# Down projection, last two column blocks: seven-product units moved to even positions, with new staging places, form schedule and hand-back of the kept columns

A Trainium2 kernel in raw Bass, reviewed for correctness before it was run.

## The reference

~~~python
import math
import jax, jax.numpy as jnp
from jax import lax
import numpy as np
D_MODEL = 2048
BATCH = 1
SEQ = 256
DEPTH = 1
CHUNK = 64
D_MIX = D_MODEL
D_LRU = D_MIX // 2
N_LRU_HEADS = 8
LRU_HEAD_DIM = D_LRU // N_LRU_HEADS
D_SC = D_MIX - D_LRU
N_SC_GROUPS = 16
SC_GROUP_DIM = D_SC // N_SC_GROUPS
LRU_CONV_W = 4
SC_CONV_W = 3
RG_C = 8.0
D_FF = 5632
EPS = 1e-6
D_IN = 2 * D_LRU + 3 * D_SC
kernel_name = "hybrid_rglru_shortconv_macaron_block"
def rmsnorm(x, g):
    xf = x.astype(jnp.float32)
    y = xf * lax.rsqrt(jnp.mean(xf * xf, axis=-1, keepdims=True) + EPS)
    return (y * g.astype(jnp.float32)).astype(x.dtype)
def swiglu(x, w_gate, w_up, w_down):
    return (jax.nn.silu(x @ w_gate) * (x @ w_up)) @ w_down
def causal_dwconv(x, w, b=None):
    k_w = w.shape[0]
    s = x.shape[1]
    xp = jnp.pad(x, ((0, 0), (k_w - 1, 0), (0, 0)))
    y = xp[:, 0:s] * w[0]
    for k in range(1, k_w):
        y = y + xp[:, k:k + s] * w[k]
    if b is not None:
        y = y + b
    return y
def rg_lru(x, w_r, b_r, w_i, b_i, lam):
    bsz, s, _ = x.shape
    xh = x.reshape(bsz, s, N_LRU_HEADS, LRU_HEAD_DIM)
    r = jax.nn.sigmoid(jnp.einsum('bshd,hde->bshe', xh, w_r) + b_r).reshape(bsz, s, D_LRU)
    i = jax.nn.sigmoid(jnp.einsum('bshd,hde->bshe', xh, w_i) + b_i).reshape(bsz, s, D_LRU)
    log_a = -RG_C * r.astype(jnp.float32) * jax.nn.softplus(-lam.astype(jnp.float32))
    a = jnp.exp(log_a)
    mult = jnp.sqrt(-jnp.expm1(2.0 * log_a))
    b = mult * (i.astype(jnp.float32) * x.astype(jnp.float32))
    def combine(left, right):
        a_l, b_l = left
        a_r, b_r_ = right
        return a_l * a_r, a_r * b_l + b_r_
    _, h = lax.associative_scan(combine, (a, b), axis=1)
    return h.astype(x.dtype)
def setup_inputs(seed: int = 0) -> dict:
    key = jax.random.key(seed)
    ks = jax.random.split(key, 32)
    f32 = jnp.float32
    def nrm(k, shape, fan_in):
        return jax.random.normal(k, shape, f32) * (fan_in ** -0.5)
    def gain(k, shape):
        return 1.0 + 0.05 * jax.random.normal(k, shape, f32)
    L = DEPTH
    u = jax.random.uniform(ks[20], (L, D_LRU), f32, 0.9, 0.999)
    a0 = u ** (1.0 / RG_C)
    lam = jnp.log(a0) - jnp.log1p(-a0)
    return {
        "x": jax.random.normal(ks[0], (BATCH, SEQ, D_MODEL), f32),
        "ffn1_pre_g": gain(ks[1], (L, D_MODEL)),
        "ffn1_w_gate": nrm(ks[2], (L, D_MODEL, D_FF), D_MODEL),
        "ffn1_w_up": nrm(ks[3], (L, D_MODEL, D_FF), D_MODEL),
        "ffn1_w_down": nrm(ks[4], (L, D_FF, D_MODEL), D_FF),
        "ffn1_post_g": gain(ks[5], (L, D_MODEL)),
        "mix_pre_g": gain(ks[6], (L, D_MODEL)),
        "w_in": nrm(ks[7], (L, D_MODEL, D_IN), D_MODEL),
        "lru_conv_w": nrm(ks[8], (L, LRU_CONV_W, D_LRU), LRU_CONV_W),
        "lru_conv_b": 0.01 * jax.random.normal(ks[9], (L, D_LRU), f32),
        "lru_w_r": nrm(ks[10], (L, N_LRU_HEADS, LRU_HEAD_DIM, LRU_HEAD_DIM), LRU_HEAD_DIM),
        "lru_b_r": 0.01 * jax.random.normal(ks[11], (L, N_LRU_HEADS, LRU_HEAD_DIM), f32),
        "lru_w_i": nrm(ks[12], (L, N_LRU_HEADS, LRU_HEAD_DIM, LRU_HEAD_DIM), LRU_HEAD_DIM),
        "lru_b_i": 0.01 * jax.random.normal(ks[13], (L, N_LRU_HEADS, LRU_HEAD_DIM), f32),
        "lru_lambda": lam,
        "sc_conv_w": nrm(ks[14], (L, SC_CONV_W, D_SC), SC_CONV_W),
        "w_out": nrm(ks[15], (L, D_MIX, D_MODEL), D_MIX),
        "mix_post_g": gain(ks[16], (L, D_MODEL)),
        "ffn2_pre_g": gain(ks[17], (L, D_MODEL)),
        "ffn2_w_gate": nrm(ks[18], (L, D_MODEL, D_FF), D_MODEL),
        "ffn2_w_up": nrm(ks[19], (L, D_MODEL, D_FF), D_MODEL),
        "ffn2_w_down": nrm(ks[21], (L, D_FF, D_MODEL), D_FF),
        "ffn2_post_g": gain(ks[22], (L, D_MODEL)),
    }
def reference(x, ffn1_pre_g, ffn1_w_gate, ffn1_w_up, ffn1_w_down, ffn1_post_g,
              mix_pre_g, w_in, lru_conv_w, lru_conv_b, lru_w_r, lru_b_r, lru_w_i, lru_b_i,
              lru_lambda, sc_conv_w, w_out, mix_post_g,
              ffn2_pre_g, ffn2_w_gate, ffn2_w_up, ffn2_w_down, ffn2_post_g):
    h = x
    for l in range(DEPTH):
        f = swiglu(rmsnorm(h, ffn1_pre_g[l]), ffn1_w_gate[l], ffn1_w_up[l], ffn1_w_down[l])
        h = h + 0.5 * rmsnorm(f, ffn1_post_g[l])
        u = rmsnorm(h, mix_pre_g[l])
        z = u @ w_in[l]
        o = np.cumsum([0, D_LRU, D_LRU, D_SC, D_SC, D_SC]).tolist()
        lru_x = z[..., o[0]:o[1]]
        lru_gate = z[..., o[1]:o[2]]
        sc_b = z[..., o[2]:o[3]]
        sc_c = z[..., o[3]:o[4]]
        sc_x = z[..., o[4]:o[5]]
        xc = causal_dwconv(lru_x, lru_conv_w[l], lru_conv_b[l])
        y_lru = rg_lru(xc, lru_w_r[l], lru_b_r[l], lru_w_i[l], lru_b_i[l], lru_lambda[l])
        y_lru = y_lru * jax.nn.gelu(lru_gate)
        y_sc = sc_b * causal_dwconv(sc_c * sc_x, sc_conv_w[l])
        y = jnp.concatenate([y_lru, y_sc], axis=-1) @ w_out[l]
        h = h + rmsnorm(y, mix_post_g[l])
        f = swiglu(rmsnorm(h, ffn2_pre_g[l]), ffn2_w_gate[l], ffn2_w_up[l], ffn2_w_down[l])
        h = h + 0.5 * rmsnorm(f, ffn2_post_g[l])
    return h
_drawn_inputs = setup_inputs
def setup_inputs(seed=0):
    import zlib
    import numpy as np
    out = dict(_drawn_inputs(seed))
    spreads = {}
    factors = {'lru_conv_b': 3.309, 'lru_b_r': 64.0, 'lru_b_i': 52.549, 'ffn2_post_g': 3.577}
    for name, (base, spread) in spreads.items():
        noise = np.random.default_rng([zlib.crc32(name.encode()), seed]).standard_normal(out[name].shape)
        drawn = base * np.exp(spread * noise) if base else spread * noise
        out[name] = __import__('jax').numpy.asarray(drawn.astype(out[name].dtype))
    for name, factor in factors.items():
        out[name] = (out[name] * factor).astype(out[name].dtype)
    return out
~~~

## The kernel before

This version passed the check below.

Parts that the change does not touch are left out, as marked.

~~~python
import concourse.bass as bass
from concourse import mybir
from contextlib import ExitStack
P = 128
TOK = 2
W = 512
GK = 2
SLOTS = 4
EPS = 1e-6
def hybrid_block_kernel(nc, x, f1_pre, f1_wg, f1_wu, f1_wd, f1_post, mix_pre, w_in, conv_w, conv_b,
                        w_r, b_r, w_i, b_i, lam, sc_w, w_out, mix_post, f2_pre, f2_wg, f2_wu, f2_wd,
                        f2_post, out):
    f32, f32r = mybir.dt.float32, mybir.dt.float32r
    ALU, ACT, AX = mybir.AluOpType, mybir.ActivationFunctionType, mybir.AxisListType
    ds = bass.ds
    D, F = f1_wg.shape[1], f1_wg.shape[2]
    DIN = w_in.shape[2]
    DL = lam.shape[1]
    HEADS = w_r.shape[1]
    TAPS_A, TAPS_B = conv_w.shape[1], sc_w.shape[1]
    T = TOK * P
    KD, KF = D // P, F // P
    MC = W // P
    NC = D // W
    FC = F // W
    JC = DL // W
    GP, GF = KD // GK, KF // GK
# ... lines 28 to 60 left out
    PAIRS = (FC - 1) // 2
    HALVES = 2 * PAIRS
    UNITS = HALVES * GP
    SEVEN = (0, 2, 4, 6)
    NS = len(SEVEN)
# ... lines 66 to 68 left out
    FORM, n_forms = {}, 0
    for p in range(GP):
        for name in (("D1", "S1", "S2", "S4") if p in SEVEN else ("D2", "D1")):
            FORM[p, name] = n_forms
            n_forms += 1
    FORM_END = n_forms
    FORM[0, "D2"] = n_forms
    n_forms += 1
    FORMS = [slice(FORM[p, name], FORM_END, 6) for p, name in ((0, "D1"), (1, "D1"), (1, "D2"), (0, "S1"), (0, "S2"), (0, "S4"))]
    FORMS.insert(1, slice(FORM[0, "D2"], n_forms))
    NF = len(FORMS)
    ROUNDS = TOK + 2 * TOK * PAIRS
    EVAC = 7
    assert FC == 2 * PAIRS + 1 and SEVEN == (0, 2, 4, 6) and NS % 2 == 0
    DU = GF - SLOTS
    DS = tuple(range(1, DU - 2, 2))
    ND = len(DS)
    N1, N5, N6, N7, N2, N4, N3, N8 = range(8)
    S1, S2, S4, D1 = range(4)
    assert GF == 22 and NC == 4 and ND == 8 and DS[-1] == DU - 3
    def lin(q, a, b):
        it, c = q
        return a * c + b if isinstance(it, int) else it * (2 * a) + (a * c + b)
    def rows(w):
        return w[0].rearrange("(k p) n -> p k n", p=P)
    ffn_w = {0: (rows(f1_wg), rows(f1_wu), rows(f1_wd)), 1: (rows(f2_wg), rows(f2_wu), rows(f2_wd))}
    w_in_v, w_out_v = rows(w_in), rows(w_out)
    x_v, out_v = rows(x), rows(out)
    keep = nc.dram_tensor("resid_keep", [P, TOK, D], f32, kind="Internal").ap()
    ctx = ExitStack()
    with ctx:
        def sb(name, shape, dt=f32):
            return ctx.enter_context(nc.sbuf_tensor(name, shape, dt))
        def sem(name):
            return ctx.enter_context(nc.semaphore(name))
        ring_at = (nc.sbuf_base + 31) // 32 * 32
        raw = sb("raw", [P, SLOTS, GK, W])
        w_hi = sb("w_hi", [P, SLOTS, GK, W], f32r)
        w_lo = sb("w_lo", [P, SLOTS, GK, W], f32r)
        xT_hi = sb("xT_hi", [P, KD, T], f32r)
        xT_lo = sb("xT_lo", [P, KD, T], f32r)
        resid = sb("resid", [P, TOK, D])
        gpost = sb("gpost", [P, D])
        act_g = sb("act_g", [P, TOK, W])
# ... lines 113 to 115 left out
        NB = 2 * KD + (TAPS_A + 4 + TAPS_B) * HEADS
# ... lines 117 to 139 left out
        hT_hi, hT_lo, o = hT_all[:, 0], hT_all[:, 1], o // 2
        hT32, _ = at("hT32", [P, KF, T], o)
        xf, o = at("xf", [P, n_forms, 2, P], 0, f32r)
        xf32, _ = at("xf32", [P, n_forms, 2, P], 0)
# ... lines 144 to 146 left out
        act_x, o = at("act_x", [P, TOK, W], o)
        assert o <= 4 * KF * T
        def over(name, shape, dt, place):
            return nc.alloc_sbuf_tensor_at(name, shape, dt, offset=place)
        ring = 4 * SLOTS * GK * W
        resid_at = ring_at + 3 * ring + 2 * 4 * KD * T
        u_raw = [over(f"u_raw{n}", [P, 2, 4, W], f32, a) for n, a in enumerate((ring_at, resid_at))]
        u_lo = [over(f"u_lo{n}", [P, 2, 4, W], f32r, a) for n, a in enumerate((ring_at, resid_at))]
        u_hi = [over(f"u_hi{n}", [P, 2, 4, W], f32r, a) for n, a in enumerate((ring_at + 2 * ring, ring_at + ring))]
        t_hi = over("t_hi", [P, 3, W], f32r, resid_at + 4 * TOK * D)
        xT_at, gpost_at = ring_at + 3 * ring, resid_at + 4 * TOK * D
        xg = over("xg", [P, ND, 4, 2, P], f32r, xT_at)
        xg32 = over("xg32", [P, ND, 4, 2, P], f32, xT_at)
        unit_size = 4 * 4 * W
        d_places = [(resid_at, ring_at + ring), (ring_at, ring_at + 2 * ring),
                    (resid_at + unit_size, ring_at + ring + unit_size), (ring_at + unit_size, ring_at + 2 * ring + unit_size),
                    (xT_at, xT_at + unit_size), (xT_at + 2 * unit_size, xT_at + 3 * unit_size)]
        d_raw = [over(f"d_raw{n}", [P, 4, W], f32, a) for n, (a, _) in enumerate(d_places)]
        d_lo = [over(f"d_lo{n}", [P, 4, W], f32r, a) for n, (a, _) in enumerate(d_places)]
        d_hi = [over(f"d_hi{n}", [P, 4, W], f32r, a) for n, (_, a) in enumerate(d_places)]
        form_tmp = over("form_tmp", [P, 2, ND, P], f32, resid_at + unit_size)
        rest_of = over("rest_of", [P, TOK, 2, W], f32, region_at)
        dsum = over("dsum", [P, 3, W], f32, gpost_at)
        dsum_lo = over("dsum_lo", [P, 3, W], f32r, gpost_at)
        dsum_hi = over("dsum_hi", [P, 3, W], f32r, gpost_at + 4 * 3 * W)
        def d_place(p):
            return p % 4 if p < DU - 2 else p - (DU - 6)
        def kept(c):
            return (hid, hid_x)[c]
        def unit(ring_of, p):
            return ring_of[p % 4 // 2][:, p % 2]
        def half(q):
# ... lines 179 to 198 left out
        ps = ctx.enter_context(nc.psum_tensor("ps", [P, 8 * W], f32))
        XP, HD = 4, 6
        def bank(n, width=W, start=0):
            if isinstance(n, int):
                return ps[:, n * W + start:n * W + start + width]
            return ps[:, ds(n * W + start, width)]
        def columns(n, width=W):
            return slice(n * width, n * width + width) if isinstance(n, int) else ds(n * width, width)
        def part(t):
# ... lines 208 to 264 left out
        act_ready = sem("act_ready")
        pair_hid = sem("pair_hid")
        hT_out = sem("hT_out")
        x32_done = sem("x32_done")
        form_sum, form_hi, form_lo = sem("form_sum"), sem("form_hi"), sem("form_lo")
        resid_kept, resid_back = sem("resid_kept"), sem("resid_back")
        d_full = [sem(f"d_full{n}") for n in range(4)]
        d_hi_done, d_lo_done, d_used = sem("d_hi_done"), sem("d_lo_done"), sem("d_used")
        d_pair, d_sums = sem("d_pair"), sem("d_sums")
        dsum_hi_done, dsum_lo_done = sem("dsum_hi_done"), sem("dsum_lo_done")
        d_form, d_form_hi, d_form_lo = sem("d_form"), sem("d_form_hi"), sem("d_form_lo")
        n1_done, n1_out = sem("n1_done"), sem("n1_out")
        n6_done, n7_done = sem("n6_done"), sem("n7_done")
        rest_ready = sem("rest_ready")
        rest_added = sem("rest_added")
        def seven(q, p):
            return p in SEVEN and (q[1] > 0 or p > 0)
        def d_loaded(f, p):
            return 16 * (f * len(range(p % 4, DU, 4)) + p // 4 + 1)
        def d_count(f, p):
            return DU * f + p + 1
        def ds_count(f, p):
            return ND * f + DS.index(p) + 1
        def unit_count(f, q, p):
            return lin(q, GP, UNITS * f + p + 1)
        def seven_count(f, q, n):
            return lin(q, NS, NS * HALVES * f + n + 1 - (f + 1))
        def sums_count(f, q, n):
            return lin(q, 2 * NS, 2 * (NS * HALVES * f + n + 1 - (f + 1)))
        def raw_count(f, q, p):
            per = 32 if p in SEVEN else 16
# ... lines 296 to 302 left out
        BLOCKS = [(0, 0), (0, 1), (1, 0), (1, 1), (0, 2), (0, 3), (1, 2), (1, 3)]
        NBLK = len(BLOCKS)
        CONV_W, CONV_B, B_R, B_I, LAM, SC_W = (
            3 * KD + HEADS * n for n in (0, TAPS_A, TAPS_A + 1, TAPS_A + 2, TAPS_A + 3, TAPS_A + 4))
        HI_FIRST = ("split:0 hi:0 split:1 hi:1 split:2 split:3 hi:2 hi:3 split:4 hi:4 split:5 hi:5 "
                    "split:6 split:7 hi:6 hi:7")
        LO_FIRST = HI_FIRST.replace("hi", "lo")
        HI = ("square:0 split:0 hi:0 split:1 split:2 square:1 hi:1 split:3 hi:2 hi:3 split:4 hi:4 "
              "split:5 hi:5 split:6 split:7 hi:6 hi:7")
        LO = ("post:0 update:0 update:1 split:0 lo:0 split:1 post:1 split:2 update:2 lo:1 update:3 "
              "lo:2 update:4 lo:3 bank:0 update:5 split:4 lo:4 bank:1 update:6 lo:5 split:6 "
              "update:7 split:7 lo:6 lo:7")
        LO_REST = LO.replace("post:0", "rest:0 post:0").replace("split:1", "rest:1 split:1")
        POOL_SPLITS = ((), (3, 5), (3, 5))
        def order(steps):
            return [(what, int(n)) for what, n in (step.split(":") for step in steps.split())]
        PHASE = ("up1", "in", "up2")
        Z = [(kind, jc) for kinds in (("gate", "lru"), ("c", "x", "b")) for jc in range(JC) for kind in kinds]
        Z_COL = {kind: n * DL for n, kind in enumerate(("lru", "gate", "b", "c", "x"))}
        NZ = len(Z)
        Z_SCALE = {(q + 1, 3 if q else 5): q for q in range(NZ)}
        Z_TAKE = {(q + 2, 0): q for q in range(NZ - 1)}
# ... lines 325 to 327 left out
        Y_PART = {(6, 6): 0, (8, 0): 1, (8, 5): 2, (NZ, 5): 3}
        block = ctx.enter_context(nc.Block())
        @block.sync
        def _(sync):
# ... lines 332 to 352 left out
            def ffn(f):
                up, down = starts[f"up{f + 1}"], starts[f"down{f + 1}"]
                w_gate, w_up, w_down = ffn_w[f]
                for j in range(GP):
                    load_chunk(Place(up), w_gate, 0, [j])
                    for k in (X_LOADS[j] if f == 0 else ()):
                        t, c = BLOCKS[k]
                        sync.dma_start(resid[:, t, columns(c)], x_v[:, t, columns(c)]).then_inc(x_in[k], 16)
                if f == 0:
                    load_small_b()
                for j in range(GP):
                    load_chunk(Place(up + GP), w_up, 0, [j])
                    if f == 1 and j == 3:
                        sync.wait_ge(resid_new, 2 * NBLK)
                        sync.dma_start(keep, resid[:]).then_inc(resid_kept, 16)
                load_half(f, w_gate, (0, 0))
                with sync.Fori(0, PAIRS - 1) as it:
# ... lines 370 to 372 left out
                for j in range(GF):
                    if j == 0:
                        sync.wait_ge(unit_used, unit_count(f, (0, HALVES - 1), 4))
                    if j == 2:
                        sync.wait_ge(unit_used, unit_count(f, (0, HALVES - 1), 5))
                    load_chunk(Place(down), w_down, 0, [j])
                    if j == 5:
                        sync.wait_ge(unit_used, unit_count(f, (0, HALVES - 1), 7))
                        load_gain((f1_post, f2_post)[f])
                pl = Place(down + GF)
                load_chunk(pl, w_down, 1, range(GF))
                for p in range(DU):
                    if p % 2 and p < 4:
                        sync.wait_ge(lo_ready, pl.count(GF - 4 + p))
                    elif p == 2:
                        sync.wait_ge(d_form, 8 * (f + 1))
                    elif p >= 4:
                        sync.wait_ge(d_used, d_count(f, p - 4))
                    sync.dma_start(d_raw[d_place(p)].rearrange("p (k n) c -> p k (n c)", k=GK),
                                   w_down[:, GK * p:GK * p + GK, 2 * W:4 * W]).then_inc(d_full[p % 4], 16)
                last = Place(down + 2 * GF)
                for j in range(2 * SLOTS):
                    if j == 2:
                        sync.wait_ge(d_used, d_count(f, DS[-1]))
                    if j < SLOTS:
                        sync.dma_start(raw[:, last.slot(j)], w_down[:, GK * (DU + j):GK * (DU + j) + GK, columns(2)]
                                       ).then_inc(raw_full[last.slot(j)], 16)
                    else:
                        load(last, j, w_down[:, GK * (DU + j - SLOTS):GK * (DU + j - SLOTS) + GK, columns(3)])
                    if j == SLOTS - 1:
                        load_gain((f1_post, f2_post)[f], 2 * W)
                        for t in range(TOK):
                            sync.dma_start(resid[:, t], keep[:, t] if f else x_v[:, t]).then_inc(resid_back, 16)
            def load_half(f, w, q):
                it, c = q
                for p in range(GP):
                    if q[1] == 0 and p < 4:
                        old = Place(starts[f"up{f + 1}"])
                        if p < 2:
                            sync.wait_ge(lo_ready, old.count(2 * GP - 3 + 2 * p))
                        elif p == 2:
                            sync.wait_ge(blk_sq, NBLK * (2 * f + 1))
                            if f:
# ... lines 416 to 437 left out
            X_LOADS = ((0, 1), (2,), (3,), (4, 5, 6, 7), (), (), (), ())
            ffn(0)
            for q, (kind, jc) in enumerate(Z):
                if q == 1:
                    sync.wait_ge(fg_done, TOK * NC)
                    load_gain(mix_post)
                    sync.wait_ge(w_used, starts["in"])
# ... lines 445 to 451 left out
            for n in range(TOK * NC):
                t, c = n // NC, n % NC
                sync.wait_ge(resid_new, 2 * NBLK + n + 1)
                sync.dma_start(out_v[:, t, columns(c)], resid[:, t, columns(c)]).then_inc(stored, 16)
            sync.wait_ge(stored, 16 * TOK * NC)
        @block.gpsimd
# ... lines 458 to 525 left out
        def _(act):
            sc = nc.scalar
            act.dma_start(small_a[:], f1_pre[0].rearrange("(k p) -> k p", p=P)).then_inc(small_a_in, 16)
            act.wait_ge(pool_set, 1)
            sc.activation(act_g[:, 0, 0:1], power[:, 0:1], ACT.Copy).then_inc(table_in, 1)
            act.wait_ge(table_in, 1)
            def split(pl, j):
                s = pl.slot(j)
                act.wait_ge(raw_full[s], pl.loaded(j))
                if not pl.first(j):
                    act.wait_ge(w_used, pl.freed(j))
                sc.copy(w_hi[:, s], raw[:, s]).then_inc(hi_ready, 1)
            def bank_square(n, t, out=act_g):
                sc.activation(out[:, t], bank(n * 2 + t), ACT.Square,
# ... lines 540 to 576 left out
            def hidden_copy(f, r, src, first, t):
                act.wait_ge(hid_xp, r)
                tiles = slice(first, first + MC) if isinstance(first, int) else ds(first, MC)
                sc.copy(hT32[:, tiles, part(t)], bank(src).rearrange("p (m q) -> p m q", q=P)).then_inc(hT_out, 1)
            def pair_copy(f, q, n, src=XB):
                t, k = n // 2, n % 2
# ... lines 583 to 589 left out
            def form_hi_of(f, *ns):
                for n in ns:
                    act.wait_ge(form_sum, NF * f + n + 1)
                    sc.copy(xf[:, FORMS[n], 0], xf32[:, FORMS[n], 1]).then_inc(form_hi, 1)
            FORMS_AT = {GP + 5: (0, 1), GP + 6: (2,), GP + 7: (3,)}
            def first_chunks(f):
                pl = Place(starts[f"up{f + 1}"])
                for j in range(GP, 2 * GP):
                    if j < GP + 4:
                        block_squares(2 * f, j - GP)
                    if f == 0 and j == GP + 6:
                        act.wait_ge(lam_neg, 1)
                        sc.activation(soft[:, 1], soft[:, 0], ACT.Sigmoid).then_inc(lam_sig, 1)
                    split(pl, j)
                    form_hi_of(f, *FORMS_AT.get(j, ()))
# ... lines 605 to 608 left out
                for t in range(TOK):
                    sc.activation(act_g[:, t], bank(t), ACT.Silu, scale=rstd[:, 1, t:t + 1]).then_inc(silu_done, 1)
                half_hi(f, (0, 0), 1)
            def half_hi(f, q, p):
# ... lines 613 to 615 left out
                if seven(q, p):
                    act.wait_ge(pair_sum[SEVEN.index(p) % 2], pair_count(f, q, SEVEN.index(p)))
                sc.copy(unit(u_hi, p), unit(u_raw, p)).then_inc(unit_hi, 1)
            def sums_hi(f, q, p):
                n = SEVEN.index(p)
                if q[1] or n > 1:
                    act.wait_ge(unit_used, seven_used(f, q, n, 1))
                act.wait_ge(sums_done, sums_count(f, q, n))
                sc.copy(t_hi[:], tsum[:, (q[1] * NS + n) % 2]).then_inc(t_hi_done, 1)
            def m1_copy(f, q):
                it, c = q
# ... lines 627 to 631 left out
                else:
                    act.wait_ge(hid_xp, lin(q, TOK, ROUNDS * f))
                sc.copy(product(q, 0), bank(M1)).then_inc(m1_out, 1)
            def half_copy(f, q, n):
                if q[1] == 0 and n < TOK:
# ... lines 637 to 671 left out
            def hidden_hi(f, b):
                r = ROUNDS * f + (TOK if b == 0 else TOK + 2 * TOK * ((b + 1) // 2))
                act.wait_ge(hT_out, r)
                tiles = slice(MC * b, MC * b + MC)
                sc.copy(hT_hi[:, tiles], hT32[:, tiles]).then_inc(hT_hi_done, 1)
            def summed_chunks(g0, n_groups, hook):
                with act.Fori(0, NC - 1) as it:
# ... lines 679 to 685 left out
            def ffn(f):
# ... lines 687 to 694 left out
                for j in range(GF):
                    if j == 0:
                        act.wait_ge(unit_used, unit_count(f, (0, HALVES - 1), 6))
                    if j == 2:
                        act.wait_ge(unit_used, unit_count(f, (0, HALVES - 1), 7))
                    if j == GP:
                        for n in range(2 * TOK):
                            pair_copy(f, (0, HALVES), n, M5 + n)
                    split(Place(down), j)
                    if j % 2 == 0 and j // 2 + 2 < FC:
                        hidden_hi(f, j // 2 + 2)
                for j in range(GF):
                    if j == GP:
                        act.wait_ge(w_used, Place(down).count(GF - 1))
                        for t in range(TOK):
                            bank_square(0, t, kept(0))
                    split(Place(down + GF), j)
                    if 3 <= j < 11 and j % 2:
                        form_hi_of_down(f, (j - 3) // 2)
                down_hi(f, 0)
                down_hi(f, 1)
                act.wait_ge(w_used, Place(down + GF).count(GF - 1))
                for t in range(TOK):
                    bank_square(1, t, kept(1))
                for p in DS:
                    down_hi(f, p + 1)
                    down_sums_hi(f, p)
                    down_hi(f, p + 2)
                    if p == DS[-1]:
                        act.wait_ge(n1_done, f + 1)
                        sc.copy(rest_of[:, 0, 0], bank(N1)).then_inc(n1_out, 1)
                last = Place(down + 2 * GF)
                for j in range(2 * SLOTS):
                    split(last, j)
                for t in range(TOK):
                    act.wait_ge(rest_added, 2 * TOK * f + t + 1)
                    bank_square(2, t)
            def form_hi_of_down(f, n):
                act.wait_ge(d_form, 8 * f + 2 * n + 2)
                sc.copy(xg[:, :, n, 0], xg32[:, :, n, 1]).then_inc(d_form_hi, 1)
            def down_hi(f, p):
                n = d_place(p)
                act.wait_ge(d_full[p % 4], d_loaded(f, p))
                if p < 4:
                    old = Place(starts[f"down{f + 1}"] + GF)
                    act.wait_ge(w_used, old.count(GF - 3 + p // 2 * 2))
                elif p == DU - 1:
                    act.wait_ge(d_used, d_count(f, DS[-1]))
                if p in DS:
                    act.wait_ge(d_pair, ds_count(f, p))
                sc.copy(d_hi[n][:], d_raw[n][:]).then_inc(d_hi_done, 1)
            def down_sums_hi(f, p):
                act.wait_ge(d_sums, 2 * ds_count(f, p))
                if p > DS[0]:
                    act.wait_ge(d_used, d_count(f, p - 2))
                sc.copy(dsum_hi[:], dsum[:]).then_inc(dsum_hi_done, 1)
            def z_scale(q):
                act.wait_ge(w_used, starts["in"] + GP * (q + 1))
                if q:
                    act.wait_ge(z_xp, q)
                else:
                    act.wait_ge(rstd_pre, 2)
                for t in range(TOK):
                    sc.activation(hid[:, t], bank(2 * (q % 2) + t), ACT.Copy, scale=rstd[:, 1, t:t + 1]
                                  ).then_inc(z_out, 1)
            def z_take(q):
# ... lines 761 to 764 left out
                for h in range(2):
                    src = bank(XP + h).rearrange("p (m q) -> p m q", q=T)
                    dst = slice(2 * h, 2 * h + 2)
                    if kind == "gate":
                        sc.activation(gl[jc][:, dst], src, ACT.Gelu_apprx_tanh).then_inc(z_taken, 1)
                    elif kind == "lru":
                        sc.copy(xpad[:, dst, pad:], src).then_inc(z_taken, 1)
                    else:
                        sc.copy(cc[:, dst], src).then_inc(z_taken, 1)
            def gates(jc, what, ms):
                for m in ms:
# ... lines 776 to 783 left out
                    elif what == "exp":
                        act.wait_ge(head_sig, hd + 1)
                        sc.activation(aa[:, m], rr[:, m], ACT.Exp, scale=sp8n[:, hd:hd + 1]).then_inc(a_done, 1)
                    else:
                        act.wait_ge(a_done, hd + 1)
                        sc.activation(rr[:, m], rr[:, m], ACT.Tanh, scale=sp4[:, hd:hd + 1]).then_inc(tanh_done, 1)
                if what == "root":
                    act.wait_ge(tanh_done, MC * (jc + 1))
                    sc.activation(bb[:], rr[:], ACT.Sqrt).then_inc(sqrt_done, 1)
            GATES = {}
            for jc in range(JC):
# ... lines 795 to 801 left out
            def mixer_steps(q, j):
# ... lines 803 to 810 left out
                if (q, j) in Y_PART:
                    n = Y_PART[q, j]
                    act.wait_ge(y_ready, n + 1)
                    sc.copy(hT_hi[:, MC * n:MC * n + MC, :], yy[:]).then_inc(y_hi, 1)
            ffn(0)
            hand_over(1)
# ... lines 817 to 828 left out
        def _(dve):
            ve = nc.vector
            steps = [0]
            def chain(ins):
                steps[0] += 1
                ins.then_inc(step, 1)
                dve.wait_ge(step, steps[0])
            def split(pl, j):
                s = pl.slot(j)
                dve.wait_ge(hi_ready, pl.count(j))
                ve.tensor_tensor(w_lo[:, s], raw[:, s], w_hi[:, s].bitcast(f32), ALU.subtract
                                 ).then_inc(lo_ready, 1)
            def gain_bank(d, n, t):
                dve.wait_ge(sq_done, n * TOK + (TOK * NC * d + t + 1))
                dve.wait_ge(gpost_in, 16 * ((1, 3, 4)[d] + (d != 1 and n >= 2)))
                out = kept(n)[:, t] if d != 1 and n < 2 else bank(n * 2 + t)
                ve.tensor_tensor(out, bank(n * 2 + t), gpost[:, columns(n)], ALU.mult).then_inc(fg_done, 1)
            def post_norm(d, t):
                k = 1 if d == 1 else 4
                dve.wait_ge(sq_done, TOK * NC * d + TOK * (NC - 1) + t + 1)
                ve.reduce_sum(tot[:, 0, t:t + 1], sums[:, 0, t], axis=AX.X).then_inc(tot_post, 1)
                dve.wait_ge(tot_post, TOK * d + t + 1)
                ve.tensor_scalar(mean[:, 0, t:t + 1], tot[:, 0, t:t + 1], k / D, k * EPS, ALU.mult, ALU.add
                                 ).then_inc(mean_post, 1)
            def update(d, n, t, c):
                dve.wait_ge(rstd_post, TOK * d + t + 1)
                if d != 1:
                    dve.wait_ge(resid_back, 32 * (d // 2 + 1))
                dve.wait_ge(fg_done, TOK * NC * d + TOK * c + t + 1)
                ve.scalar_tensor_tensor(out=resid[:, t, columns(c)], in0=kept(c)[:, t] if d != 1 and c < 2 else bank(2 * c + t),
                                        scalar=rstd[:, 0, t:t + 1], in1=resid[:, t, columns(c)],
                                        op0=ALU.mult, op1=ALU.add).then_inc(resid_new, 1)
            def block_lo(r, k):
                t, c = BLOCKS[k]
                dve.wait_ge(blk_hi, NBLK * r + k + 1)
                for m in range(MC):
                    f = MC * c + m
                    ins = ve.scalar_tensor_tensor(out=xT_lo[:, f, part(t)], in0=bank(2 * c + t, P, m * P),
                                                  scalar=cst[:, r * KD + f:r * KD + f + 1],
                                                  in1=xT_hi[:, f, part(t)].bitcast(f32),
                                                  op0=ALU.mult, op1=ALU.subtract)
                ins.then_inc(blk_lo, 1)
            def hand_over(r):
                pl = Place(starts[PHASE[r]])
                for what, n in order((LO_FIRST, LO_REST, LO)[r]):
                    if what == "split":
                        if n - 1 in POOL_SPLITS[r]:
                            dve.wait_ge(lo_ready, pl.count(n - 1))
                        split(pl, n)
                    elif what == "lo":
                        block_lo(r, n)
                    elif what == "post":
# ... lines 881 to 915 left out
            FORMS_AT = {GP + 5: (0, 1), GP + 6: (2,), GP + 7: (3,)}
# ... lines 917 to 925 left out
            def half_lo(f, q, p):
                dve.wait_ge(unit_hi, unit_count(f, q, p))
                if seven(q, p):
                    dve.wait_ge(sums_done, sums_count(f, q, SEVEN.index(p)))
                ve.tensor_tensor(unit(u_lo, p), unit(u_raw, p), unit(u_hi, p).bitcast(f32), ALU.subtract
                                 ).then_inc(unit_lo, 1)
# ... lines 932 to 1013 left out
            def ffn(f):
# ... lines 1015 to 1029 left out
                for j in range(GF):
                    if j == 0:
                        bank_sums(f, last, range(2))
                    if j == 1:
                        bank_sums(f, last, range(2, EVAC))
                    if j == 2:
                        pair_hidden(f, last, 0)
                        pair_hidden(f, last, 1)
                    split(Place(down), j)
                    if j % 2 == 0 and j // 2 + 2 < FC:
                        hidden_lo(f, j // 2 + 2)
                for j in range(GF):
                    if j == GP + 2:
                        for t in range(TOK):
                            gain_bank(2 * f, 0, t)
                    split(Place(down + GF), j)
                    if 2 <= j < 10:
                        down_form(f, j - 2)
                    elif 12 <= j < 16:
                        down_form_lo(f, j - 12)
                down_lo(f, 0)
                down_pair(f, DS[0])
                for t in range(TOK):
                    gain_bank(2 * f, 1, t)
                for p in DS:
                    down_sums(f, p)
                    down_lo(f, p)
                    down_sums_lo(f, p)
                    down_lo(f, p + 1)
                    if p < DS[-1]:
                        down_pair(f, p + 2)
                down_rest(f)
                down_lo(f, DU - 1)
                last = Place(down + 2 * GF)
                for j in range(2 * SLOTS):
                    split(last, j)
                for t in range(TOK):
                    add_rest(f, t, 2)
                for t in range(TOK):
                    gain_bank(2 * f, 2, t)
            def down_form(f, n):
                def tile(k, t):
                    first = GK * DS[0] + k
                    return hT_all[:, :, first:first + 2 * GK * (ND - 1) + 1:2 * GK, part(t)].bitcast(f32)
                if n:
                    dve.wait_ge(d_form, 8 * f + n)
                if n % 2:
                    ins = ve.tensor_tensor(xg32[:, :, n // 2, 1], form_tmp[:, 0], form_tmp[:, 1], ALU.add)
                elif n // 2 == S1:
                    ins = ve.tensor_tensor(form_tmp[:], tile(1, 1), tile(0, 1), ALU.add)
                elif n // 2 == S2:
                    ins = ve.tensor_tensor(form_tmp[:], form_tmp[:], tile(1, 0), ALU.subtract)
                elif n // 2 == S4:
                    ins = ve.tensor_tensor(form_tmp[:], tile(0, 0), form_tmp[:], ALU.subtract)
                else:
                    ins = ve.tensor_tensor(form_tmp[:], tile(1, 0), tile(1, 1), ALU.subtract)
                ins.then_inc(d_form, 1)
            def down_form_lo(f, n):
                dve.wait_ge(d_form_hi, 4 * f + n + 1)
                ve.tensor_tensor(xg[:, :, n, 1], xg32[:, :, n, 1], xg[:, :, n, 0].bitcast(f32), ALU.subtract
                                 ).then_inc(d_form_lo, 1)
            def down_lo(f, p):
                n = d_place(p)
                dve.wait_ge(d_hi_done, d_count(f, p))
                if p in DS:
                    dve.wait_ge(d_sums, 2 * ds_count(f, p))
                ve.tensor_tensor(d_lo[n][:], d_raw[n][:], d_hi[n][:].bitcast(f32), ALU.subtract).then_inc(d_lo_done, 1)
            def down_pair(f, p):
                b = d_raw[d_place(p)]
                dve.wait_ge(d_full[p % 4], d_loaded(f, p))
                ve.tensor_tensor(b[:, B12], b[:, B11], b[:, B12], ALU.add).then_inc(d_pair, 1)
            def down_sums(f, p):
                b = d_raw[d_place(p)]
                dve.wait_ge(d_pair, ds_count(f, p))
                if p > DS[0]:
                    dve.wait_ge(d_used, d_count(f, p - 2))
                else:
                    dve.wait_ge(fg_done, TOK * NC * 2 * f + 2 * TOK)
                ve.tensor_tensor(dsum[:, U2], b[:, B12], b[:, B22], ALU.subtract).then_inc(d_sums, 1)
                dve.wait_ge(d_sums, 2 * ds_count(f, p) - 1)
# ... lines 1110 to 1114 left out
            def down_rest(f):
                n11, n12, n21, n22 = (rest_of[:, t, n] for t in range(TOK) for n in range(2))
                dve.wait_ge(n1_out, f + 1)
                dve.wait_ge(n6_done, f + 1)
                ve.tensor_tensor(n12, bank(N6), n11, ALU.add).then_inc(rest_ready, 1)
                dve.wait_ge(n7_done, f + 1)
                dve.wait_ge(rest_ready, 4 * f + 1)
                ve.tensor_tensor(n21, n12, bank(N7), ALU.subtract).then_inc(rest_ready, 1)
                ve.tensor_tensor(n12, bank(N5), n12, ALU.subtract).then_inc(rest_ready, 1)
                dve.wait_ge(rest_ready, 4 * f + 2)
                ve.tensor_tensor(n22, bank(N5), n21, ALU.subtract).then_inc(rest_ready, 1)
            def add_rest(f, t, c):
                pl = Place(starts[f"down{f + 1}"] + 2 * GF)
                dve.wait_ge(rest_ready, 4 * (f + 1))
                if c == 2:
                    dve.wait_ge(w_used, pl.count(SLOTS - 1))
                elif t == 0:
                    dve.wait_ge(tok0_done, (2 + NC) * f + 2)
                else:
                    dve.wait_ge(w_used, pl.count(2 * SLOTS - 1))
                ve.tensor_tensor(bank(2 * c + t), bank(2 * c + t), rest_of[:, t, c - 2], ALU.add).then_inc(rest_added, 1)
            def softplus(what):
                s, q, neg, w, w2 = (soft[:, n] for n in range(5))
# ... lines 1138 to 1175 left out
            def lru_conv(jc, m):
                hd = jc * MC + m
                dve.wait_ge(z_taken, 2 * Z.index(("lru", jc)) + 2)
                if jc:
                    dve.wait_ge(head_mm, MC * jc)
# ... lines 1181 to 1217 left out
            def short_conv(jc, m):
                ft = jc * MC + m
                dve.wait_ge(z_taken, 2 * Z.index(("x", jc)) + 2)
                dve.wait_ge(y_ready, 2 + jc)
                conv(yc, m, pad + 1 - TAPS_B, TAPS_B, SC_W + ft, None)
            LRU_CONV = {(Z.index(("lru", jc)) + 2, 1 + m): (jc, m) for jc in range(JC) for m in range(MC)}
            LRU = {(5, 0): (0, "ix"),
# ... lines 1225 to 1227 left out
            SHORT = {(7, 7): ((0, 0),), (8, 0): ((0, 1),), (8, 1): ((0, 2),), (8, 2): ((0, 3),),
# ... lines 1229 to 1268 left out
        def _(pe):
# ... lines 1270 to 1474 left out
            def down_unit(f, p):
# ... lines 1476 to 1479 left out
                def plain(n, x1, b1, x2, b2):
                    three(bank(n), x1, *b1, p == 0, False)
                    return three(bank(n), x2, *b2, False, False)
                pe.wait_ge(d_lo_done, d_count(f, p))
                if p not in DS:
                    plain(N8, a21, b12, a22, b22)
                    plain(N2, a11, b11, a12, b21)
                    plain(N3, a11, b12, a12, b22)
                    plain(N4, a21, b11, a22, b21).then_inc(d_used, 1)
                    return
                first = p == DS[0]
# ... lines 1491 to 1494 left out
                if first:
                    pe.wait_ge(fg_done, TOK * NC * 2 * f + TOK)
                last = three(bank(N1), a11, *b11, first, end)
                if end:
                    last.then_inc(n1_done, 1)
                three(bank(N2), a12, *b21, False, False)
                if first:
# ... lines 1502 to 1504 left out
                if first:
                    pe.wait_ge(fg_done, TOK * NC * 2 * f + 2 * TOK)
                pe.wait_ge(dsum_lo_done, ds_count(f, p))
                last = three(bank(N6), form(S2), *sum_of(U2), first, end)
# ... lines 1509 to 1511 left out
                if end:
                    last.then_inc(n7_done, 1)
                three(bank(N4), a22, *sum_of(V4), False, False).then_inc(d_used, 1)
            def down_last(f, pl, r):
                for j in range(SLOTS):
# ... lines 1517 to 1552 left out
            HEADS_AT = {(Z.index(("lru", jc)) + dq, j): (jc, ms) for jc in range(JC)
# ... lines 1554 to 1585 left out
_INS = ["x", "ffn1_pre_g", "ffn1_w_gate", "ffn1_w_up", "ffn1_w_down", "ffn1_post_g", "mix_pre_g", "w_in",
        "lru_conv_w", "lru_conv_b", "lru_w_r", "lru_b_r", "lru_w_i", "lru_b_i", "lru_lambda", "sc_conv_w",
        "w_out", "mix_post_g", "ffn2_pre_g", "ffn2_w_gate", "ffn2_w_up", "ffn2_w_down", "ffn2_post_g"]
def kernel(**inputs):
# ... lines 1590 to 1595 left out
    for name in _INS:
        a = _np.ascontiguousarray(inputs[name])
        arrays[f"in_{name}"] = a
        args.append(nc.dram_tensor(f"in_{name}", a.shape, _mybir.dt.from_np(a.dtype), kind="ExternalInput").ap())
    shape = tuple(inputs["x"].shape)
    args.append(nc.dram_tensor("out_0", shape, _mybir.dt.float32, kind="ExternalOutput").ap())
# ... lines 1602 to 1605 left out
~~~

## The change

The seven-product units of the down projection move from p = 1, 3, ..., 15 to p = 2, 4, ..., 16. Two plain units then run first while banks 2 and 3 are still being evacuated, and only one plain unit follows the last seven-product unit. The `xg` forms now have to live through unit 16, so the staging places of units 16 and 17 move from the `xT` area onto `hT` tiles that are already consumed. The form work is spread over more chunks, the first splits of the closing chunks go ahead of `down_rest`, and ScalarE copies the kept columns 0 and 1 back into PSUM so that `update` always reads a bank.

~~~diff
--- before.py
+++ after.py
@@ -80,13 +80,13 @@
     ROUNDS = TOK + 2 * TOK * PAIRS
     EVAC = 7
     assert FC == 2 * PAIRS + 1 and SEVEN == (0, 2, 4, 6) and NS % 2 == 0
     DU = GF - SLOTS
-    DS = tuple(range(1, DU - 2, 2))
+    DS = tuple(range(2, DU, 2))
     ND = len(DS)
     N1, N5, N6, N7, N2, N4, N3, N8 = range(8)
     S1, S2, S4, D1 = range(4)
-    assert GF == 22 and NC == 4 and ND == 8 and DS[-1] == DU - 3
+    assert GF == 22 and NC == 4 and ND == 8 and DS[-1] == DU - 2
     def lin(q, a, b):
         it, c = q
         return a * c + b if isinstance(it, int) else it * (2 * a) + (a * c + b)
     def rows(w):
@@ -159,9 +159,10 @@
         xg32 = over("xg32", [P, ND, 4, 2, P], f32, xT_at)
         unit_size = 4 * 4 * W
         d_places = [(resid_at, ring_at + ring), (ring_at, ring_at + 2 * ring),
                     (resid_at + unit_size, ring_at + ring + unit_size), (ring_at + unit_size, ring_at + 2 * ring + unit_size),
-                    (xT_at, xT_at + unit_size), (xT_at + 2 * unit_size, xT_at + 3 * unit_size)]
+                    (region_at + unit_size, region_at + 2 * unit_size),
+                    (region_at + 4 * KF * T, region_at + 4 * KF * T + unit_size)]
         d_raw = [over(f"d_raw{n}", [P, 4, W], f32, a) for n, (a, _) in enumerate(d_places)]
         d_lo = [over(f"d_lo{n}", [P, 4, W], f32r, a) for n, (a, _) in enumerate(d_places)]
         d_hi = [over(f"d_hi{n}", [P, 4, W], f32r, a) for n, (_, a) in enumerate(d_places)]
         form_tmp = over("form_tmp", [P, 2, ND, P], f32, resid_at + unit_size)
@@ -276,8 +277,9 @@
         n1_done, n1_out = sem("n1_done"), sem("n1_out")
         n6_done, n7_done = sem("n6_done"), sem("n7_done")
         rest_ready = sem("rest_ready")
         rest_added = sem("rest_added")
+        kept_out = sem("kept_out")
         def seven(q, p):
             return p in SEVEN and (q[1] > 0 or p > 0)
         def d_loaded(f, p):
             return 16 * (f * len(range(p % 4, DU, 4)) + p // 4 + 1)
@@ -392,9 +394,9 @@
                                    w_down[:, GK * p:GK * p + GK, 2 * W:4 * W]).then_inc(d_full[p % 4], 16)
                 last = Place(down + 2 * GF)
                 for j in range(2 * SLOTS):
                     if j == 2:
-                        sync.wait_ge(d_used, d_count(f, DS[-1]))
+                        sync.wait_ge(d_used, d_count(f, DU - 3))
                     if j < SLOTS:
                         sync.dma_start(raw[:, last.slot(j)], w_down[:, GK * (DU + j):GK * (DU + j) + GK, columns(2)]
                                        ).then_inc(raw_full[last.slot(j)], 16)
                     else:
@@ -708,25 +710,33 @@
                         act.wait_ge(w_used, Place(down).count(GF - 1))
                         for t in range(TOK):
                             bank_square(0, t, kept(0))
                     split(Place(down + GF), j)
-                    if 3 <= j < 11 and j % 2:
-                        form_hi_of_down(f, (j - 3) // 2)
+                    if j in (6, 9, 12, 15):
+                        form_hi_of_down(f, j // 3 - 2)
                 down_hi(f, 0)
                 down_hi(f, 1)
                 act.wait_ge(w_used, Place(down + GF).count(GF - 1))
                 for t in range(TOK):
                     bank_square(1, t, kept(1))
+                down_hi(f, 2)
                 for p in DS:
                     down_hi(f, p + 1)
                     down_sums_hi(f, p)
-                    down_hi(f, p + 2)
-                    if p == DS[-1]:
-                        act.wait_ge(n1_done, f + 1)
-                        sc.copy(rest_of[:, 0, 0], bank(N1)).then_inc(n1_out, 1)
+                    if p < DS[-1]:
+                        down_hi(f, p + 2)
                 last = Place(down + 2 * GF)
-                for j in range(2 * SLOTS):
+                for j in range(SLOTS):
                     split(last, j)
+                act.wait_ge(n1_done, f + 1)
+                sc.copy(rest_of[:, 0, 0], bank(N1)).then_inc(n1_out, 1)
+                for j in range(SLOTS, 2 * SLOTS):
+                    split(last, j)
+                act.wait_ge(rest_ready, 4 * (f + 1))
+                for c in range(2):
+                    act.wait_ge(fg_done, TOK * NC * 2 * f + TOK * (c + 1))
+                    for t in range(TOK):
+                        sc.copy(bank(2 * c + t), kept(c)[:, t]).then_inc(kept_out, 1)
                 for t in range(TOK):
                     act.wait_ge(rest_added, 2 * TOK * f + t + 1)
                     bank_square(2, t)
             def form_hi_of_down(f, n):
@@ -737,10 +747,8 @@
                 act.wait_ge(d_full[p % 4], d_loaded(f, p))
                 if p < 4:
                     old = Place(starts[f"down{f + 1}"] + GF)
                     act.wait_ge(w_used, old.count(GF - 3 + p // 2 * 2))
-                elif p == DU - 1:
-                    act.wait_ge(d_used, d_count(f, DS[-1]))
                 if p in DS:
                     act.wait_ge(d_pair, ds_count(f, p))
                 sc.copy(d_hi[n][:], d_raw[n][:]).then_inc(d_hi_done, 1)
             def down_sums_hi(f, p):
@@ -853,10 +861,12 @@
             def update(d, n, t, c):
                 dve.wait_ge(rstd_post, TOK * d + t + 1)
                 if d != 1:
                     dve.wait_ge(resid_back, 32 * (d // 2 + 1))
+                    if c < 2:
+                        dve.wait_ge(kept_out, 2 * TOK * (d // 2) + TOK * c + t + 1)
                 dve.wait_ge(fg_done, TOK * NC * d + TOK * c + t + 1)
-                ve.scalar_tensor_tensor(out=resid[:, t, columns(c)], in0=kept(c)[:, t] if d != 1 and c < 2 else bank(2 * c + t),
+                ve.scalar_tensor_tensor(out=resid[:, t, columns(c)], in0=bank(2 * c + t),
                                         scalar=rstd[:, 0, t:t + 1], in1=resid[:, t, columns(c)],
                                         op0=ALU.mult, op1=ALU.add).then_inc(resid_new, 1)
             def block_lo(r, k):
                 t, c = BLOCKS[k]
@@ -1042,27 +1052,29 @@
                     if j == GP + 2:
                         for t in range(TOK):
                             gain_bank(2 * f, 0, t)
                     split(Place(down + GF), j)
-                    if 2 <= j < 10:
-                        down_form(f, j - 2)
-                    elif 12 <= j < 16:
-                        down_form_lo(f, j - 12)
+                    if j in (2, 3, 5, 6, 8, 9, 11, 12):
+                        down_form(f, (2, 3, 5, 6, 8, 9, 11, 12).index(j))
+                    elif j in (7, 13, 16, 18):
+                        down_form_lo(f, (7, 13, 16, 18).index(j))
                 down_lo(f, 0)
-                down_pair(f, DS[0])
+                down_lo(f, 1)
                 for t in range(TOK):
                     gain_bank(2 * f, 1, t)
+                down_pair(f, DS[0])
                 for p in DS:
                     down_sums(f, p)
                     down_lo(f, p)
                     down_sums_lo(f, p)
                     down_lo(f, p + 1)
                     if p < DS[-1]:
                         down_pair(f, p + 2)
+                last = Place(down + 2 * GF)
+                for j in range(SLOTS):
+                    split(last, j)
                 down_rest(f)
-                down_lo(f, DU - 1)
-                last = Place(down + 2 * GF)
-                for j in range(2 * SLOTS):
+                for j in range(SLOTS, 2 * SLOTS):
                     split(last, j)
                 for t in range(TOK):
                     add_rest(f, t, 2)
                 for t in range(TOK):
~~~

## The check

The check is the build for the chip, then a run in the instruction-level simulator with its race detector on. The run must end, and the outputs must be finite and agree with the reference within bounds. The ways it can end:

A. it passes
B. a data race: two accesses to the same memory (SBUF, PSUM or DRAM) that nothing orders, a PSUM bank conflict among them
C. a semaphore race: a wait that different increments can meet, or an increment or clear that is not ordered with a wait and can change what the wait sees
D. deadlock or hang: instructions wait on each other for ever, whether the build finds the cycle, the simulator stops, or the run times out
E. NaN or inf turns up in an output or on the way
F. wrong values: finite, but they differ from the reference by more than the check allows
G. a read of memory that was never written or still holds another tile's data, or an access out of bounds
H. the build refuses the kernel: no space, an operand or instruction that the hardware rules do not allow, or a check of the builder such as low-precision accumulation
I. the chip stops the program with an error

## The review, before the run

Constants: GF = 22, DU = 18, DS = (2, 4, ..., 16), ND = 8. A unit place is 8192 bytes per partition. One `hT` tile is 1024 bytes, and unit p reads tiles 2p and 2p+1.

**New places 4 and 5.**
- Place 4 covers `hT_hi` tiles 8–15 (raw/lo) and 16–23 (hi), which units 4–11 read.
- The load of p = 16 waits for `d_count(f, 12)`, so those reads are over.
- Place 5 covers `hT_lo` tiles 0–15, units 0–7, and its load waits for unit 13.
- DVE's `down_form` reads end before the `d_form` wait at p = 2.
- `rest_of` stays in tiles 0–7 of `hT_hi` and touches neither place.
- `xg` fills the whole 32768-byte `xT` area and is no longer overwritten. Removing the `DU - 1` wait in `down_hi` is therefore sound.

**Order and counts.**
- ACT runs `down_hi` in the order 0, 1, 2, 3, ..., 17. DVE runs `down_lo` in the same order, so `d_count` matches on both.
- `down_pair(2)` precedes what `down_hi(2)` waits for, and no cycle appears.
- Forms: ACT at j = 6, 9, 12, 15 needs `d_form` 2, 4, 6, 8, which DVE reaches at j = 3, 6, 9, 12. The lo steps at 7, 13, 16, 18 come after the hi copies.
- The `tile` slice starts at 4+k with step 4 and ends at 32+k, which matches DS.

**Closing splits.** DVE does splits 0–3, `down_rest`, then 4–7. ACT does splits 0–3, the N1 copy, then 4–7. `n1_out` and `lo_ready` are both supplied before anyone needs them, so there is no deadlock.

**PSUM hand-back.**
- ACT writes banks 0–3 after `rest_ready` reaches 4(f+1), so N1, N5, N6 and N7 have been read, and after `fg_done` for that column.
- PE is then in banks 4–7.
- `kept_out` rises 4 per FFN, in c-then-t order, which equals the wait in `update`. The writes are fp32 and full width.

**Raw slots in `last`.** Slots 0 and 1 share place 1, last used by unit 13. Slots 2 and 3 share place 3, last used by unit 15. Slots 0 and 1 are covered by the wait `d_count(f, 13)` in front of the load of p = 17, slots 2 and 3 by the wait `d_count(f, DU - 3)`. It also covers the `resid` reload over places 0 and 2 (units 12 and 14).

**Least trusted place: that same wait and what follows it.** At `j == SLOTS - 1` the sync queue runs `load_gain((f1_post, f2_post)[f], 2 * W)`. This refills the second half of `gpost`, bytes 4096–8192.

`dsum` lies at `gpost_at` for 6144 bytes and `dsum_hi` at `gpost_at + 6144`. The refill therefore lands on `dsum[:, 2]`, which holds lo parts after `down_sums_lo`, and on `dsum_hi[:, 0]`.

Before the change, the wait at j = 2 named `DS[-1]`, which was 15. It was both the last user of raw slots 2 and 3 and the last user of the sums. Now the last user of the sums is unit 16, while the wait still stops at 15: `d_used >= 18f + 16` instead of 18f + 17.

Loads j = 2 and j = 3 and the gain load follow with no further wait. Meanwhile:
- DVE may fill `dsum` for unit 16 once unit 14 is used.
- ACT fills `dsum_hi` after `d_sums`.
- PE reads both in unit 16, for example `three(bank(N6), form(S2), *sum_of(U2), ...)`, after it has already signalled unit 15.

Nothing on the sync queue waits for unit 16. The later `gpost_in` wait orders only `gain_bank`.

The body of `load_gain` is not shown. Its other callers place their own waits in front of it (`unit_used` for the first gain, `fg_done` for `mix_post`), so a hidden wait on `d_used` is unlikely. The Trainium skill's "DMA: Bandwidth & Descriptors" leaves ordering to semaphores, and none is present here.

With the detector on, this unordered DMA write against the DVE, ACT and PE accesses should be reported before any wrong sums reach the output.

Chances: A 8%, B 84%, C 1%, D 2%, E 0.5%, F 3%, G 1%, H 0.3%, I 0.2%.

Forecast: B.

## The result

The version failed with a data race.

~~~text
RaceCondition: Single-core race (core 0)
WRITE(gpost) without proper synchronization with prior op READ(dsum_hi_88) which is DVE instruction #476, but this WRITE is only synchronized with DVE instructions through #471. The current op is SDMA packets on HWDGE queue of SP (qSPDynamicHW) engines 0,1,2,3,4,5,6,7,8,9,10,11,12,13,14,15 (#257 on engine 0).
Prior Instruction I-4339 : DVE TensorTensor wait:S[dsum_hi_done]>=8 out=[dt.float32r@dsum_lo_87_set:[[1536, 128], [1, 1536]]] in=[dt.float32@dsum_86_set:[[1536, 128], [1, 1536]], dt.float32@dsum_hi_88_set:[[1536, 128], [1, 1536]]] op=AluOpType.subtract  update:S[dsum_lo_done]++1
Current Instruction I-576 :  SP DMACopy out=[dt.float32@gpost_set+1024:[[2048, 128], [1, 1024]]] in=[dt.float32@in_ffn1_post_g_set+1024:[[0, 128], [1, 1024]]] queue=qSPDynamicHW mode=Copy oob_is_err=True cce_op=AluOpType.bypass single_packet=False ant_dge_precooked=True  update:S[gpost_in]+=16
~~~

## The repair

A later version passed the same check. Against the failing version:

~~~diff
--- before.py
+++ after.py
@@ -396,21 +396,22 @@
                 for j in range(2 * SLOTS):
                     if j == 2:
                         sync.wait_ge(d_used, d_count(f, DU - 3))
                     if j < SLOTS:
                         sync.dma_start(raw[:, last.slot(j)], w_down[:, GK * (DU + j):GK * (DU + j) + GK, columns(2)]
                                        ).then_inc(raw_full[last.slot(j)], 16)
                     else:
                         load(last, j, w_down[:, GK * (DU + j - SLOTS):GK * (DU + j - SLOTS) + GK, columns(3)])
                     if j == SLOTS - 1:
-                        load_gain((f1_post, f2_post)[f], 2 * W)
                         for t in range(TOK):
                             sync.dma_start(resid[:, t], keep[:, t] if f else x_v[:, t]).then_inc(resid_back, 16)
+                        sync.wait_ge(d_used, d_count(f, DS[-1]))
+                        load_gain((f1_post, f2_post)[f], 2 * W)
             def load_half(f, w, q):
                 it, c = q
                 for p in range(GP):
                     if q[1] == 0 and p < 4:
                         old = Place(starts[f"up{f + 1}"])
                         if p < 2:
                             sync.wait_ge(lo_ready, old.count(2 * GP - 3 + 2 * p))
                         elif p == 2:
                             sync.wait_ge(blk_sq, NBLK * (2 * f + 1))
~~~

## Why

The fault is one wait that guarded two things. In `last`, the sync queue holds back at j = 2. Before the change the line was `sync.wait_ge(d_used, d_count(f, DS[-1]))`, with `DS[-1]` = 15. Unit 15 was then both the last user of place 3, which raw slots 2 and 3 reuse, and the last unit that used the sums in `dsum` and `dsum_hi`.

The change moves `DS` to (2, 4, ..., 16) and rewrites the wait as `d_count(f, DU - 3)`, which is still unit 15. That remains right for the raw slots, and for the `resid` reload over places 0 and 2 (units 12 and 14). It is no longer right for the sums, whose last user is now unit 16.

The sums share memory with `gpost`. `dsum` and `dsum_lo` lie at `gpost_at` for 3 × 512 × 4 = 6144 bytes. `dsum_hi` lies at `gpost_at + 4 * 3 * W`, from byte 6144 on. At j = 3 the queue runs `load_gain((f1_post, f2_post)[f], 2 * W)`. The message shows this DMA writing 1024 elements from `gpost_set+1024`, which is bytes 4096 to 8191. That covers `dsum[:, 2]` and `dsum_hi[:, 0]`.

The numbers in the message fit.
- The wait `S[dsum_hi_done]>=8` with f = 0 is `ds_count` 8, so the DVE subtract is the sums' lo step of unit 16.
- The sync queue has waited for `d_used` >= 16, which is unit 15. PE gave that signal after waiting for `d_lo_done` >= 16, which is `down_lo` of p = 15. This is DVE #471.
- From there DVE runs `down_pair` for 16 (#472), two steps of `down_sums` (#473 and #474, since `d_sums` rises by 2 per unit), `down_lo` for 16 (#475) and `down_sums_lo` (#476). The last is the read the tool names.

Nothing on the sync queue between the j = 2 wait and the gain load waits for any of these five instructions. The gain DMA may therefore land while unit 16's sums are being made, split or read.

The repair adds `sync.wait_ge(d_used, d_count(f, DS[-1]))`, now 17 for f = 0, directly in front of `load_gain`. Unit 16 raises `d_used` on its last matmul group, `three(bank(N4), a22, *sum_of(V4), False, False)`. PE has by then passed `dsum_lo_done` for that unit, which in turn follows `dsum_hi_done`. So the DVE and ACT accesses and PE's own reads all precede the DMA. This is a real ordering, not a silenced check, and the later version passed.

Moving `load_gain` behind the two `resid` loads is not needed for safety. It lets those loads go out without waiting for unit 16, which they do not need. The j = 2 wait stays at `DU - 3`. The new staging places, form schedule and bank copies are also unchanged, so none of them made the check fail.

The tool stopped at its first report, in the first FFN. It does not show whether any value came out wrong, or which other pairs it would have reported: PE's reads of `dsum_hi`, or the same place in the second FFN. The body of `load_gain` is left out; the message confirms that it supplied no sufficient wait.

## On a chip

The harm would be real in kind: the gain DMA could replace part of unit 16's sum operands, or DVE and ACT could overwrite freshly loaded gains, and both give wrong values without an error. This rests on the overlapping addresses and missing wait in the code, and on the Trainium skill's page "DMA: Bandwidth & Descriptors", which leaves ordering to semaphore waits. Whether the timing on a chip would actually hit the window is not run.

## The review in hindsight

The review was right. The deciding step was to ask what else the j = 2 wait had protected besides the raw slots: "It was both the last user of raw slots 2 and 3 and the last user of the sums." It then worked out the byte range of the gain load against `dsum` and `dsum_hi`, and the count 18f + 16 against the 18f + 17 needed. The tool's message names that DMA and a DVE read of `dsum_hi` in unit 16.

One step rested on inference: the body of `load_gain` is left out, and the review argued from its other callers, which place their own waits in front of it. It said so openly, and the run bore it out. The places it closed, such as staging places 4 and 5 and the removed `DU - 1` wait in `down_hi`, are unchanged in the version that passed.

## What to carry to other kernels

When a wait is rewritten, or the work it stands for is renumbered, even if its value stays the same as here, list every later instruction on that queue that relied on it, not only the next one. Here the raw loads were still covered, while a gain load one trip further on was not. Where overlays alias a buffer, compare byte ranges and find the last user of each alias again after any renumbering of units. Place the stronger wait directly in front of the one transfer that needs it, so that transfers ahead of it on the queue can still go early.
